# FFN rework in a list-scheduled four-layer hybrid kernel: normalisation moved before the transposes, Silu on ScalarE, weight differences formed by accumulating DMAs, one more chunk in the token phase, scheduler costs adjusted

A Trainium2 kernel in Tile, reviewed for correctness before it was run.

## The reference

~~~python
import jax
import jax.numpy as jnp
from jax import lax
import numpy as np
D_MODEL = 1024
BATCH = 1
SEQ = 256
DEPTH = 4
N_MIXERS = 3
D_FF = 2816
NORM_EPS = 1e-6
N_SUBLAYER_NORMS = 6
SWA_HEADS = 16
SWA_KV_HEADS = 4
SWA_GROUP = SWA_HEADS // SWA_KV_HEADS
SWA_HEAD_DIM = 64
SWA_WINDOW = 128
SWA_BLOCK = 128
GLA_HEADS = 4
GLA_DK = D_MODEL // 2
GLA_DV = D_MODEL
GLA_DK_HEAD = GLA_DK // GLA_HEADS
GLA_DV_HEAD = GLA_DV // GLA_HEADS
GLA_GATE_RANK = 16
GLA_GATE_TEMP = 16.0
GLA_CHUNK = 64
GLA_NORM_EPS = 1e-5
RWKV_HEAD_SIZE = 64
RWKV_HEADS = D_MODEL // RWKV_HEAD_SIZE
RWKV_DECAY_LORA = 64
RWKV_AAA_LORA = 64
RWKV_GATE_LORA = 160
RWKV_LNX_EPS = 64e-5
RWKV_N_SHIFT = 6
N_SWA_LAYERS = (DEPTH + 2) // 3
N_GLA_LAYERS = (DEPTH + 1) // 3
N_RWKV_LAYERS = DEPTH // 3
kernel_name = 'hybrid_swa_gla_rwkv7_macaron'
def rmsnorm(x, g, eps=NORM_EPS):
    xf = x.astype(jnp.float32)
    y = xf * lax.rsqrt(jnp.mean(xf * xf, axis=-1, keepdims=True) + eps)
    return (y * g.astype(jnp.float32)).astype(x.dtype)
def swiglu(x, w_in, w_out):
    gate, up = jnp.split(x @ w_in, 2, axis=-1)
    return (jax.nn.silu(gate) * up) @ w_out
def swa_attention(x, w_qkv, b_qkv, sinks, w_o, b_o):
    bsz, seq, _ = x.shape
    nb = seq // SWA_BLOCK
    qkv = x @ w_qkv + b_qkv
    q, k, v = jnp.split(qkv, [SWA_HEADS * SWA_HEAD_DIM, (SWA_HEADS + SWA_KV_HEADS) * SWA_HEAD_DIM], axis=-1)
    q = q.reshape(bsz, nb, SWA_BLOCK, SWA_KV_HEADS, SWA_GROUP, SWA_HEAD_DIM)
    k = k.reshape(bsz, nb, SWA_BLOCK, SWA_KV_HEADS, SWA_HEAD_DIM)
    v = v.reshape(bsz, nb, SWA_BLOCK, SWA_KV_HEADS, SWA_HEAD_DIM)
    def with_prev(t):
        prev = jnp.concatenate([jnp.zeros_like(t[:, :1]), t[:, :-1]], axis=1)
        return jnp.concatenate([prev, t], axis=2)
    kb, vb = with_prev(k), with_prev(v)
    scores = jnp.einsum('bnqhgd,bnkhd->bnhgqk', q, kb).astype(jnp.float32) * (SWA_HEAD_DIM ** -0.5)
    q_rel = jnp.arange(SWA_BLOCK)[:, None] + SWA_BLOCK
    k_rel = jnp.arange(2 * SWA_BLOCK)[None, :]
    dist = q_rel - k_rel
    band = (dist >= 0) & (dist < SWA_WINDOW)
    has_prev = (jnp.arange(nb) > 0)[:, None, None] | (k_rel >= SWA_BLOCK)[None]
    valid = band[None] & has_prev
    scores = jnp.where(valid[None, :, None, None], scores, -jnp.inf)
    sink = sinks.astype(jnp.float32).reshape(SWA_KV_HEADS, SWA_GROUP)[None, None, :, :, None, None]
    sink = jnp.broadcast_to(sink, scores.shape[:-1] + (1,))
    probs = jax.nn.softmax(jnp.concatenate([scores, sink], axis=-1), axis=-1)[..., :-1]
    out = jnp.einsum('bnhgqk,bnkhd->bnqhgd', probs.astype(vb.dtype), vb)
    return out.reshape(bsz, seq, SWA_HEADS * SWA_HEAD_DIM) @ w_o + b_o
def gla_attention(x, w_in, w_gate2, b_gate, norm_g, w_o):
    bsz, seq, _ = x.shape
    nc = seq // GLA_CHUNK
    splits = [GLA_DK, 2 * GLA_DK, 2 * GLA_DK + GLA_DV, 2 * GLA_DK + 2 * GLA_DV]
    q, k, v, g_out, g_low = jnp.split(x @ w_in, splits, axis=-1)
    log_alpha = jax.nn.log_sigmoid((g_low @ w_gate2 + b_gate).astype(jnp.float32)) / GLA_GATE_TEMP
    def to_chunks(t, d):
        t = t.astype(jnp.float32).reshape(bsz, nc, GLA_CHUNK, GLA_HEADS, d)
        return t.transpose(1, 0, 3, 2, 4)
    qc = to_chunks(q, GLA_DK_HEAD) * (GLA_DK_HEAD ** -0.5)
    kc = to_chunks(k, GLA_DK_HEAD)
    vc = to_chunks(v, GLA_DV_HEAD)
    gc = to_chunks(log_alpha, GLA_DK_HEAD)
    causal = jnp.tril(jnp.ones((GLA_CHUNK, GLA_CHUNK), dtype=bool))[None, None, :, :, None]
    def chunk_step(state, inp):
        q_t, k_t, v_t, g_t = inp
        b = jnp.cumsum(g_t, axis=2)
        o_inter = jnp.einsum('bhik,bhkv->bhiv', q_t * jnp.exp(b), state)
        rel = jnp.where(causal, b[:, :, :, None, :] - b[:, :, None, :, :], -jnp.inf)
        scores = jnp.einsum('bhik,bhjk,bhijk->bhij', q_t, k_t, jnp.exp(rel))
        o_intra = jnp.einsum('bhij,bhjv->bhiv', scores, v_t)
        b_last = b[:, :, -1:, :]
        state = (state * jnp.exp(b_last[:, :, 0, :])[..., None]
                 + jnp.einsum('bhjk,bhjv->bhkv', k_t * jnp.exp(b_last - b), v_t))
        return state, o_inter + o_intra
    state0 = jnp.zeros((bsz, GLA_HEADS, GLA_DK_HEAD, GLA_DV_HEAD), jnp.float32)
    _, o = lax.scan(chunk_step, state0, (qc, kc, vc, gc))
    o = o.transpose(1, 0, 3, 2, 4).reshape(bsz, seq, GLA_HEADS, GLA_DV_HEAD)
    o = rmsnorm(o, norm_g, GLA_NORM_EPS).reshape(bsz, seq, GLA_DV)
    o = (o * jax.nn.silu(g_out.astype(jnp.float32))).astype(x.dtype)
    return o @ w_o
def rwkv7_time_mix(x, mu, w_rkv, w0, w1, w2, a0, a1, a2, g1, g2, k_k, k_a, r_k, lnx_g, lnx_b, w_o):
    bsz, seq, _ = x.shape
    H, N = RWKV_HEADS, RWKV_HEAD_SIZE
    f32 = jnp.float32
    xx = jnp.pad(x, ((0, 0), (1, 0), (0, 0)))[:, :-1] - x
    xr, xw, xk, xv, xa, xg = (x + xx * mu[i] for i in range(RWKV_N_SHIFT))
    r = xr @ w_rkv[0]
    k = xk @ w_rkv[1]
    v = xv @ w_rkv[2]
    w = -jax.nn.softplus(-(w0 + jnp.tanh(xw @ w1) @ w2).astype(f32)) - 0.5
    decay = jnp.exp(-jnp.exp(w))
    a = jax.nn.sigmoid((a0 + (xa @ a1) @ a2).astype(f32))
    g = jax.nn.sigmoid(xg @ g1) @ g2
    kk = (k * k_k).astype(f32).reshape(bsz, seq, H, N)
    kk = kk / jnp.maximum(jnp.sqrt(jnp.sum(kk * kk, axis=-1, keepdims=True)), 1e-12)
    k = k.astype(f32) * (1.0 + (a - 1.0) * k_a.astype(f32))
    def heads(t):
        return t.astype(f32).reshape(bsz, seq, H, N)
    r_h, k_h, v_h, a_h, w_h = heads(r), heads(k), heads(v), heads(a), heads(decay)
    tm = lambda t: t.transpose(1, 0, 2, 3)
    xs = (tm(r_h), tm(w_h), tm(k_h), tm(v_h), tm(-kk), tm(kk * a_h))
    def step(state, inp):
        r_t, w_t, k_t, v_t, a_t, b_t = inp
        sa = jnp.einsum('bhij,bhj->bhi', state, a_t)
        state = (state * w_t[:, :, None, :] + sa[..., None] * b_t[:, :, None, :]
                 + v_t[..., None] * k_t[:, :, None, :])
        return state, jnp.einsum('bhij,bhj->bhi', state, r_t)
    _, y = lax.scan(step, jnp.zeros((bsz, H, N, N), f32), xs)
    y = y.transpose(1, 0, 2, 3)
    mean = jnp.mean(y, axis=-1, keepdims=True)
    var = jnp.mean(jnp.square(y - mean), axis=-1, keepdims=True)
    y = ((y - mean) * lax.rsqrt(var + RWKV_LNX_EPS)).reshape(bsz, seq, D_MODEL)
    y = y * lnx_g.astype(f32) + lnx_b.astype(f32)
    bonus = jnp.sum(r_h * k_h * r_k.astype(f32), axis=-1, keepdims=True) * v_h
    y = y + bonus.reshape(bsz, seq, D_MODEL)
    return (y * g.astype(f32)).astype(x.dtype) @ w_o
def setup_inputs(seed: int = 0) -> dict:
    key = jax.random.key(seed)
    ks = iter(list(jax.random.split(key, 32)))
    def nrm(shape, scale):
        return jax.random.normal(next(ks), shape, jnp.float32) * scale
    nA, nB, nC = N_SWA_LAYERS, N_GLA_LAYERS, N_RWKV_LAYERS
    qkv_w = (SWA_HEADS + 2 * SWA_KV_HEADS) * SWA_HEAD_DIM
    gla_in_w = 2 * GLA_DK + 2 * GLA_DV + GLA_GATE_RANK
    D = D_MODEL
    return {
        'x': nrm((BATCH, SEQ, D), 1.0),
        'norm_g': 1.0 + nrm((DEPTH, N_SUBLAYER_NORMS, D), 0.02),
        'ffn_w_in': nrm((DEPTH, 2, D, 2 * D_FF), D ** -0.5),
        'ffn_w_out': nrm((DEPTH, 2, D_FF, D), D_FF ** -0.5),
        'swa_w_qkv': nrm((nA, D, qkv_w), D ** -0.5),
        'swa_b_qkv': nrm((nA, qkv_w), 0.02),
        'swa_sinks': nrm((nA, SWA_HEADS), 1.0),
        'swa_w_o': nrm((nA, SWA_HEADS * SWA_HEAD_DIM, D), (SWA_HEADS * SWA_HEAD_DIM) ** -0.5),
        'swa_b_o': nrm((nA, D), 0.02),
        'gla_w_in': nrm((nB, D, gla_in_w), D ** -0.5),
        'gla_w_gate2': nrm((nB, GLA_GATE_RANK, GLA_DK), GLA_GATE_RANK ** -0.5),
        'gla_b_gate': nrm((nB, GLA_DK), 0.1),
        'gla_norm_g': 1.0 + nrm((nB, GLA_DV_HEAD), 0.02),
        'gla_w_o': nrm((nB, GLA_DV, D), GLA_DV ** -0.5),
        'rwkv_mu': jax.random.uniform(next(ks), (nC, RWKV_N_SHIFT, D), jnp.float32),
        'rwkv_w_rkv': nrm((nC, 3, D, D), D ** -0.5),
        'rwkv_w0': jax.random.uniform(next(ks), (nC, D), jnp.float32, -6.0, -1.0),
        'rwkv_w1': nrm((nC, D, RWKV_DECAY_LORA), D ** -0.5),
        'rwkv_w2': nrm((nC, RWKV_DECAY_LORA, D), 0.1 * RWKV_DECAY_LORA ** -0.5),
        'rwkv_a0': nrm((nC, D), 0.1),
        'rwkv_a1': nrm((nC, D, RWKV_AAA_LORA), D ** -0.5),
        'rwkv_a2': nrm((nC, RWKV_AAA_LORA, D), 0.1 * RWKV_AAA_LORA ** -0.5),
        'rwkv_g1': nrm((nC, D, RWKV_GATE_LORA), D ** -0.5),
        'rwkv_g2': nrm((nC, RWKV_GATE_LORA, D), RWKV_GATE_LORA ** -0.5),
        'rwkv_k_k': 0.85 + nrm((nC, D), 0.02),
        'rwkv_k_a': 1.0 + nrm((nC, D), 0.02),
        'rwkv_r_k': nrm((nC, RWKV_HEADS, RWKV_HEAD_SIZE), 0.1),
        'rwkv_lnx_g': 1.0 + nrm((nC, D), 0.02),
        'rwkv_lnx_b': nrm((nC, D), 0.02),
        'rwkv_w_o': nrm((nC, D, D), D ** -0.5),
    }
def reference(x, norm_g, ffn_w_in, ffn_w_out,
              swa_w_qkv, swa_b_qkv, swa_sinks, swa_w_o, swa_b_o,
              gla_w_in, gla_w_gate2, gla_b_gate, gla_norm_g, gla_w_o,
              rwkv_mu, rwkv_w_rkv, rwkv_w0, rwkv_w1, rwkv_w2, rwkv_a0, rwkv_a1, rwkv_a2,
              rwkv_g1, rwkv_g2, rwkv_k_k, rwkv_k_a, rwkv_r_k, rwkv_lnx_g, rwkv_lnx_b, rwkv_w_o):
    h = x
    for layer in range(DEPTH):
        g = norm_g[layer]
        ff = swiglu(rmsnorm(h, g[0]), ffn_w_in[layer, 0], ffn_w_out[layer, 0])
        h = h + 0.5 * rmsnorm(ff, g[1])
        u = rmsnorm(h, g[2])
        kind = layer % N_MIXERS
        j = layer // N_MIXERS
        if kind == 0:
            m = swa_attention(u, swa_w_qkv[j], swa_b_qkv[j], swa_sinks[j], swa_w_o[j], swa_b_o[j])
        elif kind == 1:
            m = gla_attention(u, gla_w_in[j], gla_w_gate2[j], gla_b_gate[j], gla_norm_g[j], gla_w_o[j])
        else:
            m = rwkv7_time_mix(u, rwkv_mu[j], rwkv_w_rkv[j], rwkv_w0[j], rwkv_w1[j], rwkv_w2[j],
                               rwkv_a0[j], rwkv_a1[j], rwkv_a2[j], rwkv_g1[j], rwkv_g2[j],
                               rwkv_k_k[j], rwkv_k_a[j], rwkv_r_k[j], rwkv_lnx_g[j], rwkv_lnx_b[j],
                               rwkv_w_o[j])
        h = h + rmsnorm(m, g[3])
        ff = swiglu(rmsnorm(h, g[4]), ffn_w_in[layer, 1], ffn_w_out[layer, 1])
        h = h + 0.5 * rmsnorm(ff, g[5])
    return h
_first_inputs = setup_inputs
def setup_inputs(seed=0):
    import zlib
    import numpy as np
    out = dict(_first_inputs(seed))
    spreads = {}
    factors = {'gla_norm_g': 4.259,
     'rwkv_w1': 8.0,
     'rwkv_w2': 8.0,
     'rwkv_a0': 2.763,
     'rwkv_a1': 2.829,
     'rwkv_a2': 2.827,
     'rwkv_k_k': 5.155,
     'rwkv_k_a': 3.871,
     'rwkv_lnx_g': 6.654,
     'rwkv_lnx_b': 4.131}
    for name, (base, spread) in spreads.items():
        noise = np.random.default_rng([zlib.crc32(name.encode()), seed]).standard_normal(out[name].shape)
        drawn = base * np.exp(spread * noise) if base else spread * noise
        out[name] = jnp.asarray(drawn.astype(out[name].dtype))
    for name, factor in factors.items():
        out[name] = (out[name] * factor).astype(out[name].dtype)
    return out
_narrow_inputs = setup_inputs
def setup_inputs(seed=0):
    out = dict(_narrow_inputs(seed))
    wider = {'gla_norm_g': 4.69, 'rwkv_k_k': 7.34, 'rwkv_lnx_g': 7.24, 'rwkv_lnx_b': 7.29}
    for name, times in wider.items():
        mean = out[name].mean()
        out[name] = (mean + times * (out[name] - mean)).astype(out[name].dtype)
    return out
_drawn_inputs = setup_inputs
def setup_inputs(seed=0):
    import zlib
    import numpy as np
    out = dict(_drawn_inputs(seed))
    spreads = {}
    factors = {}
    for name, (base, spread) in spreads.items():
        noise = np.random.default_rng([zlib.crc32(name.encode()), seed]).standard_normal(out[name].shape)
        drawn = base * np.exp(spread * noise) if base else spread * noise
        out[name] = jnp.asarray(drawn.astype(out[name].dtype))
    for name, factor in factors.items():
        out[name] = (out[name] * factor).astype(out[name].dtype)
    return out
~~~

## The kernel before

This version passed the check below.

Parts that the change does not touch are left out, as marked.

~~~python
import bisect
from itertools import zip_longest
from contextlib import ExitStack, contextmanager
import numpy as np
import concourse.bass as bass
import concourse.tile as tile
from concourse import mybir
from concourse._compat import with_exitstack
F32 = mybir.dt.float32
F32R = mybir.dt.float32r
I32 = mybir.dt.int32
BF16 = mybir.dt.bfloat16
AF = mybir.ActivationFunctionType
ALU = mybir.AluOpType
AX = mybir.AxisListType
PSUM = bass.MemoryType.PSUM
P = 128
D = 1024
KD = D // P
DFF = 2816
CH = 256
NCH = DFF // CH
NT = 2
EPS = 1e-6
LEVELS = (64, 32, 16, 8, 4, 2, 1)
# ... lines 26 to 46 left out
class Virtual:
# ... lines 48 to 54 left out
    def at(self, slot):
# ... lines 56 to 67 left out
        if len(self.shape) == 3:
            x = x.rearrange("p (a b) -> p a b", a=self.shape[1])
        elif len(self.shape) == 4:
            x = x.rearrange("p (a b c) -> p a b c", a=self.shape[1], b=self.shape[2])
        return x
class Slots:
    def __init__(self, pool, name, width, n, pattern):
        self.pool, self.name, self.width, self.n, self.pattern, self.count = pool, name, width, n, pattern, 0
    def place(self, i, dt):
        self.count += 1
        w = self.width * (2 if dt == BF16 else 1)
        return self.pool.tile([P, w], dt, tag=f"{self.name}{i}", name=f"{self.name}{i}_{self.count}")
class Op:
    __slots__ = ("eng", "calls", "key", "deps", "users", "cost", "lat", "tiles", "pos", "start",
                 "end", "ready", "prio", "window", "table", "half", "fill")
class Engine:
    def __init__(self, rec, name):
        self._rec, self._name = rec, name
    def __getattr__(self, fn):
        return lambda *a, **k: self._rec.add(self._name, fn, a, k)
ENGINES = ("tensor", "vector", "scalar", "gpsimd", "sync")
LAT = {"tensor": {"tensor": 0.0, "vector": 197.0, "scalar": 197.0, "gpsimd": 197.0, "sync": 200.0},
       "vector": {"tensor": 233.0, "vector": 127.0, "scalar": 130.0, "gpsimd": 155.0, "sync": 200.0},
       "scalar": {"tensor": 270.0, "vector": 152.0, "scalar": 143.0, "gpsimd": 180.0, "sync": 200.0},
       "gpsimd": {"tensor": 220.0, "vector": 60.0, "scalar": 100.0, "gpsimd": 122.0, "sync": 200.0},
       "sync": {"tensor": 0.0, "vector": 0.0, "scalar": 0.0, "gpsimd": 0.0, "sync": 0.0}}
TICK = 10240 / 3
WARM = 3060.0
HALF = 120.0
TURN = 3000.0
FILL = 300.0
READ = 130.0
SLACK = 300.0
URGENT = 3000.0
START = 900.0
HORIZON = 150000.0
BACKLOG = 3000.0
SPLIT_LEAD = 6000.0
WIDE = 1.0
SPLIT_WINDOW = 24000.0
LOAD_WINDOW = 24000.0
LAG = 16000.0
NEAR = 4000.0
STEPS = 5, 3
DEFER = 16000.0
MID = 16000.0
OLD = 2
WARMUP = 9
LATE = 6000.0
TAIL = 4
AHEAD = 8000.0
RESERVE = 16
class Recorder:
    def __init__(self, nc, classes):
        self.nc, self.classes = nc, classes
        self.ops = []
        self.tiles = []
        self.filler = None
        self.base, self.pe, self.rate, self.shift, self.kind, self.span = 0.0, 0.0, 1, 0.0, None, 0.0
        self.joined, self.open = None, False
        for e in ENGINES:
            setattr(self, e, Engine(self, e))
# ... lines 130 to 134 left out
    def together(self):
        self.joined, self.open = None, True
        yield
        self.joined, self.open = None, False
    def fixed(self, place, shape, dt=F32):
        return Virtual(None, shape, dt, Slots(None, None, None, 1, place))
    @staticmethod
    def region(ap):
# ... lines 143 to 152 left out
        return p0, p0 + pn, m
    def add(self, eng, fn, args, kw):
        op, first = self.joined, False
        if op is None:
            op, first = Op(), True
            op.eng, op.calls = eng, []
            op.deps, op.users, op.tiles = set(), [], []
            op.window, op.table, op.half, op.fill = None, None, False, 0
            op.cost, op.lat, op.key = 0.0, 0.0, 0.0
            op.pos = len(self.ops)
# ... lines 163 to 168 left out
        out = None
        for i, (k, v) in enumerate([(None, x) for x in args] + list(kw.items())):
            if isinstance(v, Virtual):
                v = v[:]
            if not isinstance(v, View):
                continue
            ap = v.at(0)
            w = i == 0 or k in ("accum_out", "out")
            if w and out is None:
                out = ap
            acc.append((v.tile, w, ap))
        for tile, w, ap in acc:
# ... lines 181 to 184 left out
            for e in tile.log:
                o, ow, q0, q1, qm = e
                if o == op.pos or not (w or ow) or q1 <= p0 or p1 <= q0 or not (m & qm):
                    keep.append(e)
                    continue
                op.deps.add(o)
                if not (w and p0 <= q0 and q1 <= p1 and (m & qm) == qm):
                    keep.append(e)
            keep.append((op.pos, w, p0, p1, m))
            tile.log = keep
            if w and eng == "tensor":
                if tile.group not in (None, op.pos):
                    op.deps.add(tile.group)
                tile.group = op.pos
            if tile not in op.tiles:
                op.tiles.append(tile)
                tile.uses.append(op.pos)
        op.deps.discard(op.pos)
        cost, lat = self.price(op, fn, args, kw, out, [(t.kind, a) for t, _, a in acc])
        op.cost, op.lat = op.cost + cost, op.lat + lat
        for d in op.deps - before:
# ... lines 206 to 208 left out
        op.key = max([op.key] + [self.ops[d].key for d in op.deps])
        if self.kind is None:
            op.prio = op.key
        elif self.kind == "near":
            op.prio, op.window = op.key, NEAR
        elif self.kind == "load":
            op.prio, op.window = op.key, LOAD_WINDOW * (WIDE if self.rate > 1 else 1.0)
        else:
            op.prio, op.window = op.key - SPLIT_LEAD, SPLIT_WINDOW * (WIDE if self.rate > 1 else 1.0)
        if eng == "tensor":
            self.pe += cost
    def price(self, op, fn, args, kw, out, acc):
        if op.eng == "sync":
            return 60.0, acc[0][1].nbytes() / 340.0
        size = lambda a: a.free_size()
        n = max(size(a) for _, a in acc) if fn == "tensor_reduce" else size(out)
        psum = any(k == "ps" for k, _ in acc)
        column = sum(isinstance(x, (View, Virtual)) for x in [kw.get("scale"), kw.get("bias")] + list(args[2:4]))
        if op.eng == "tensor":
            if fn == "transpose":
                return 109.0, 2 * n
            k = acc[1][1].partition_size() / P
            if acc[1][1].dtype == F32R:
                return (4.0 + n * 0.4453 if n >= 256 else 107.0 + n * 0.83), n * k
            if out.partition_size() <= 64 or k == 0.5:
                op.half = True
                size = max(116.0, n * 1.82) if out.partition_size() <= 64 else max(224.0, n * 1.82)
                return size * (0.5 if self.open else 1.0), 2 * n * k
            return max(224.0, n * 1.82), 4 * n * k
        if op.eng == "scalar":
            c = (51 if acc[1][0] == "ps" else 94) + 0.833 * n
            c += 93 * column + 93 * ("accum_out" in kw)
            f = args[2]
            op.table = "ln" if f == AF.Ln else None if f in (AF.Copy, AF.Identity, AF.Square, AF.Abs) else "exp"
            return c, 0.0
        if op.eng == "vector":
            if fn == "scalar_tensor_tensor" and not isinstance(args[2], float):
                column = 1
            else:
                column = int(fn == "tensor_scalar" and not isinstance(args[2], float))
            fast = fn in ("tensor_copy", "tensor_scalar") and not psum
            return 70 + 60 * column + (0.52 if fast else 1.04) * n, 0.0
        if fn == "tensor_tensor":
            return 300 + 165.0 * n if args[3] == ALU.pow else 120 + 1.1 * n, 0.0
        if fn == "tensor_copy":
            return 60 + 3.57 * n, 0.0
        if fn == "memset":
            return 36 + 0.42 * n, 0.0
        return 165 + 0.8 * n + 9 * (n / out.shape[-1]), 0.0
    def occupancy(self, rank):
        n = len(self.ops)
        occ = {k: np.zeros(n + 1, np.int64) for k in self.classes}
        for t in self.tiles:
            if t.uses and t.kind in occ:
                r = [rank[i] for i in t.uses]
                t.first, t.left = min(r), len(t.uses)
                occ[t.kind][t.first] += 1
                occ[t.kind][max(r) + 1] -= 1
        return {k: np.cumsum(v) for k, v in occ.items()}
    def schedule(self):
        ops, n = self.ops, len(self.ops)
# ... lines 270 to 273 left out
        occ = self.occupancy(rank)
        bufs = {k: v.n for k, v in self.classes.items()}
        for k in bufs:
            if occ[k].max() > bufs[k]:
                w = order[min(int(occ[k].argmax()), n - 1)]
                raise RuntimeError(f"{k}: {occ[k].max()} slots at {ops[w].key} {ops[w].calls[0][0]}, {bufs[k]} there")
        free = {k: [(0.0, i) for i in range(b)] for k, b in bufs.items()}
        cand = {e: [] for e in ENGINES}
        clock = dict.fromkeys(ENGINES, START)
        cols = []
        dma, table, half, front, done = 0.0, "exp", False, 0, [False] * n
        left = [len(o.deps) for o in ops]
        for i, o in enumerate(ops):
            o.ready = 0.0
            if not left[i]:
                bisect.insort(cand[o.eng], (o.prio, i))
        best, dirty = {}, set(ENGINES)
        result = []
        while len(result) < n:
            now = ops[order[front]].key
            for e in dirty:
                b, least, blocked = None, 0.0, False
                for p, i in cand[e]:
                    if p > now + HORIZON:
                        blocked = True
                        break
                    o = ops[i]
                    if o.window is not None and o.key > now + o.window:
                        blocked = True
                        continue
                    s = max(clock[e], o.ready)
                    if e == "sync":
                        s = max(s, dma - BACKLOG)
                    elif e == "tensor" and half != o.half and o.key > now + TURN:
                        s = max(s, clock[e] + HALF)
                    elif o.table is not None and o.table != table:
                        s += 1300.0
                    wait = SLACK if o.window is not None and e != "sync" and o.key > now + URGENT else 0.0
                    if b is not None and s + wait >= least:
                        continue
                    need = {}
                    for t in o.tiles:
                        if t.reader is not None and t.reader[0] != e:
                            s = max(s, t.reader[1] + READ)
                        if t.slot is None and t.kind is not None:
                            f = free[t.kind]
                            j = need[t.kind] = need.get(t.kind, -1) + 1
                            keep = RESERVE if t.kind == "m2" and o.window is not None and o.key > now + AHEAD else 0
                            if j + keep >= len(f) or (t.first > front and occ[t.kind][front:t.first].max() + j >= bufs[t.kind]):
                                s = None
                                break
                            s = max(s, f[j][0])
                    if s is None:
                        blocked = True
                        continue
                    if b is None or s + wait < least:
                        b, least = (s, p, i), s + wait
                        if least <= clock[e]:
                            break
                best[e] = (b, blocked)
            s, p, i = min((b for b, _ in best.values() if b is not None), default=(None,) * 3)
            if i is None:
                raise RuntimeError("no call can be made")
            o = ops[i]
            e = o.eng
            dirty = {e}
            since = None
            for t in o.tiles:
                if t.slot is None and t.kind is not None:
                    f = free[t.kind]
                    since, t.slot = f.pop(0)
                    if t.first > front:
                        occ[t.kind][front:t.first] += 1
                    dirty.update(x for x in ENGINES if best[x][0] is not None)
            if o.table is not None:
                table = o.table
            d = o.cost
            if e == "tensor":
                if half != o.half:
                    s = max(s, clock[e] + HALF)
                tick = int(s / TICK)
                while len(cols) <= tick:
                    cols.append(0.0)
                slow = 2 if not tick or cols[tick - 1] < WARM else 1
                d *= slow
                cols[tick] += o.lat
                if since is not None and self.filler is not None:
                    since = max(since, clock[e])
                    o.fill = max(0, int((s - since - FILL) / (214.0 * slow)))
                    for x in range(o.fill):
                        cols[int((since + 214.0 * slow * x) / TICK)] += 512.0
                half = o.half
            clock[e] = s + d
            o.start, o.end = s, s + d
            if e == "sync":
                dma = max(dma, s) + o.lat
                o.end = dma + 2000.0
            result.append(i)
            done[i] = True
            cand[e].remove((o.prio, i))
            freed = False
            for t in o.tiles:
                t.free_at = max(t.free_at, o.end + 200.0)
                if t.kind == "ps" and e != "tensor":
                    t.reader = e, o.end
                t.left -= 1
                if not t.left and t.kind in free:
                    bisect.insort(free[t.kind], (t.free_at, t.slot))
                    freed = True
            for u in o.users:
                x = ops[u]
                x.ready = max(x.ready, o.end + LAT[e][x.eng])
                left[u] -= 1
                if not left[u]:
                    bisect.insort(cand[x.eng], (x.prio, u))
                    dirty.add(x.eng)
            moved = False
            while front < n and done[order[front]]:
                front += 1
                moved = True
            if freed or moved:
                dirty.update(x for x in ENGINES if best[x][1])
        self.span = max(clock.values())
        return result
    def emit(self):
        fix = lambda v: (v[:] if isinstance(v, Virtual) else v).at(None) if isinstance(v, (View, Virtual)) else v
        for i in self.schedule():
            o = self.ops[i]
            for _ in range(o.fill):
                x = fix(self.filler)
                self.nc.tensor.matmul(fix(o.tiles[0][:, :P]), lhsT=x, rhs=x, start=True, stop=True)
            for fn, args, kw in o.calls:
                getattr(getattr(self.nc, o.eng), fn)(*[fix(v) for v in args], **{k: fix(v) for k, v in kw.items()})
class Weight:
    def __init__(self, hi, lo):
        self.hi, self.lo = hi, lo
SLOTS = {"m2": (512, 87), "hf": (256, 14), "q": (128, 7), "ti": (16, 12), "ps": (512, 8)}
class Trunk:
    def __init__(self, ctx, tc, a):
        self.a = a
        pool = lambda name, **kw: ctx.enter_context(tc.tile_pool(name=name, bufs=1, **kw))
        with tc.tile_pool(name="patterns", bufs=1) as scratch:
            patterns = {k: scratch.tile([P, w], F32, tag=k, name=f"pattern_{k}") for k, (w, _) in SLOTS.items()}
        const, slots, psum = pool("const"), pool("slots"), pool("psum", space=PSUM)
        classes = {}
        for k, (w, n) in SLOTS.items():
            classes[k] = Slots(psum if k == "ps" else slots, k, w, n, patterns[k])
        self.nc = Recorder(tc.nc, classes)
# ... lines 422 to 424 left out
    def fixed(self, shape, tag, dt=F32):
# ... lines 426 to 430 left out
        return self.nc.fixed(self.const.tile([P, n], F32, tag=tag, name=tag), shape, dt)
    def psum(self):
        return self.nc.tile("ps", [P, 512])
    def m2(self, shape=None, dt=F32):
        return self.nc.tile("m2", shape or [P, 512], dt)
    def pair(self, shape=None, dt=F32):
        return [self.m2(shape, dt) for _ in range(2)]
    def hf(self, shape, dt=F32):
        return self.nc.tile("hf", shape, dt)
    def q(self, shape, dt=F32):
        return self.nc.tile("q", shape, dt)
    def ti(self, shape):
        return self.nc.tile("ti", shape)
# ... lines 444 to 447 left out
    def setup(self):
        nc, a = self.nc, self.a
        self.h = [self.fixed([P, D], f"h{t}") for t in range(NT)]
        def load(t):
            for j in range(2):
                nc.sync.dma_start(self.h[t][:, j * 512:(j + 1) * 512], a["x"][0, t * P:(t + 1) * P, j * 512:(j + 1) * 512])
# ... lines 454 to 488 left out
    def level(self, w, m):
# ... lines 490 to 495 left out
        return w
    def weight(self, src, view=None, n=512):
        nc = self.nc
        w, hi, lo = self.m2(), self.m2(dt=F32R), self.m2(dt=F32R)
# ... lines 500 to 520 left out
    def xk(u, k):
        return tuple(x[k // 4][:, k % 4, :] for x in u)
    def col(self, n, scale, k):
        return self.gT[scale][:, k, n:n + 1]
    def project(self, u, key, src, out, cols=512):
        for k in range(KD):
            w = self.once((key, k), lambda: self.weight(src[:, k, :], None, cols))
            self.mm3(out, self.xk(u, k), (w.hi, w.lo), k == 0, k == KD - 1)
    def project_out(self, u, key, src, out):
        for k in range(KD):
            for i in range(2):
                w = self.once((key, k, i), lambda: self.weight(src[:, k, i * 512:(i + 1) * 512]))
                self.mm3(out[i][:], self.xk(u, k), (w.hi, w.lo), k == 0, k == KD - 1)
    def rsqrt(self, ssq, add, n=1):
# ... lines 535 to 538 left out
        return r
    def meansq(self, t):
        nc = self.nc
        s, r = self.ti([P, 2]), self.ti([P, 16])
# ... lines 543 to 546 left out
        return r
    def rstd(self, t):
        r = self.meansq(t)
        self.nc.gpsimd.tensor_tensor(r[:, :1], r[:, :1], self.nhalf[:, :1], ALU.pow)
# ... lines 551 to 553 left out
    def split_evac(self, j, dst, val, part=slice(0, 4)):
# ... lines 555 to 557 left out
        nc.vector.tensor_tensor(lo, val, hi, ALU.subtract)
    def transpose4(self, src):
        p = self.psum()
        for i in range(4):
            self.nc.tensor.transpose(p[:, i * P:(i + 1) * P], src[:, i * P:(i + 1) * P], self.ident[:])
        return p[:].rearrange("p (k n) -> p k n", k=4)
    def split_T(self, t, src):
        u = self.new_uT(t)
        for j in range(2):
            self.split_evac(j, u, self.transpose4(src[j]))
        return u
    def split_gain(self, x, hi, lo, n, scale, k):
        nc, g = self.nc, self.col(n, scale, k)
        nc.scalar.activation(hi, x, AF.Copy, scale=g)
        nc.vector.scalar_tensor_tensor(lo, x, g, hi, ALU.mult, ALU.subtract)
    def prenorm(self, t, n):
        u = self.new_uT(t)
        for j in range(2):
            v = self.transpose4(self.h[t][:, j * 512:(j + 1) * 512])
            for k in range(4):
                self.split_gain(v[:, k, :], u[0][j][:, k, :], u[1][j][:, k, :], n, 32, 4 * j + k)
        return u, self.rstd(t)
    def row(self, src, mul=1.0):
        r = []
        for j in range(src.shape[1] // 512):
            g = self.m2()
            self.nc.kind = "load"
            self.nc.sync.dma_start(g[:], src[:, j * 512:(j + 1) * 512].partition_broadcast(P))
            self.nc.kind = "split"
            if mul != 1.0:
                self.nc.vector.tensor_scalar(g[:], g[:], float(mul), None, ALU.mult)
# ... lines 589 to 591 left out
    def gain(self, n, mul):
        return self.row(self.a["norm_g"][n // 6, n % 6:n % 6 + 1, :], mul)
    def postnorm(self, t, src, g, eps=D * EPS):
        nc = self.nc
        s = self.ti([P, 2])
        q = self.junk
        h, tmp = self.h[t], self.pair()
        for j in range(2):
            nc.scalar.activation(q[:, j * 512:(j + 1) * 512], src[j], AF.Square, accum_out=s[:, j:j + 1])
            nc.vector.tensor_tensor(tmp[j][:], src[j], g[j][:], ALU.mult)
        r = self.ti([P, 16])
        nc.vector.scalar_tensor_tensor(r[:, :1], s[:, :1], eps, s[:, 1:], ALU.add, ALU.add)
        nc.gpsimd.tensor_tensor(r[:, :1], r[:, :1], self.nhalf[:, :1], ALU.pow)
        for j in range(2):
            c = slice(j * 512, (j + 1) * 512)
            nc.vector.scalar_tensor_tensor(h[:, c], tmp[j][:], r[:, :1], h[:, c], ALU.mult, ALU.add)
    @staticmethod
    def halves(x):
        return [x[:, :512], x[:, 512:]]
    def ffn_prenorm(self, t, uh, ul, n):
        nc = self.nc
        for j in range(2):
            v = self.transpose4(self.h[t][:, j * 512:(j + 1) * 512])
            for k in range(4):
                i = 2 * j + k // 2
                self.split_gain(v[:, k, :], uh[i][:, k % 2, t, :], ul[i][:, k % 2, t, :], n, 16, 4 * j + k)
        r, eps = self.meansq(t), self.ti([P, 1])
        nc.vector.tensor_scalar(eps[:], r[:, :1], D * EPS / 4, None, ALU.mult)
        nc.gpsimd.tensor_tensor(r[:, :1], r[:, :1], self.nhalf[:, :1], ALU.pow)
        return r, eps
    def ffn(self, l, f, start):
        nc = self.nc
        w_in = self.a["ffn_w_in"][l, f].rearrange("(k p) (two n) -> p k two n", p=P, two=2)
        w_out = self.a["ffn_w_out"][l, f].rearrange("(k p) n -> p k n", p=P)
        n0 = 6 * l + 4 * f
        uh, ul = ([self.m2([P, 2, NT, P], F32R) for _ in range(4)] for _ in "hl")
        GT = nc.vector.tensor_tensor
        def load_in(c, k):
            return self.once(("ffn", l, f, c, k), lambda: self.weight(
                w_in[:, k, :, c * CH:(c + 1) * CH], lambda x: x.rearrange("p (s n) -> p s n", s=2)))
        def load_half(c, j, k):
            cols = slice(c * CH + j * P, c * CH + (j + 1) * P)
            return self.weight([w_in[:, k + i, :, cols] for i in range(2)],
                               lambda x: [x[:, i * CH:(i + 1) * CH].rearrange("p (s n) -> p s n", s=2) for i in range(2)])
        def split(x, dt):
            hi, lo = dt(), dt()
            nc.scalar.activation(hi[:], x, AF.Copy)
            nc.vector.tensor_tensor(lo[:], x, hi[:], ALU.subtract)
            return hi, lo
        def weights(c):
            b = {}
            nc.kind = "load"
            for j in range(2):
                for i in range(2):
                    w = b[2 - j, i + 1] = self.m2()
                    nc.sync.dma_start(w[:], w_out[:, 2 * c + j, i * 512:(i + 1) * 512])
            nc.kind = "split"
            T = {n: self.m2() for n in (1, 2, 3, 4)}
            for n, x, y in ((1, b[1, 2], b[1, 1]), (2, b[2, 2], T[1]), (4, b[2, 1], T[2]), (3, b[2, 2], b[1, 2])):
                GT(T[n][:], x[:], y[:], ALU.subtract)
            r = {n: split(w[:], lambda: self.m2(dt=F32R)) for n, w in (
                (1, b[1, 1]), (2, b[2, 1]), (3, b[2, 2]), (5, T[1]), (6, T[2]), (7, T[3]), (4, T[4]))}
            nc.kind = None
            return r
        def hidden(th):
            a12, a22, a11, a21 = (th[:, j, t, :] for j in range(2) for t in range(NT))
            S = self.m2([P, 4, P])
            s = [None] + [S[:, n, :] for n in range(4)]
            GT(s[1], a21, a22, ALU.add)
            GT(s[2], s[1], a11, ALU.subtract)
            GT(s[3], a11, a21, ALU.subtract)
            GT(s[4], a12, s[2], ALU.subtract)
            three = th[:].rearrange("p j t n -> p (j t) n")[:, :3]
            x = split(three, lambda: self.m2([P, 3, P], F32R))
            y = split(S[:], lambda: self.m2([P, 4, P], F32R))
            return {n: tuple(v[:, m, :] for v in z) for n, z, m in (
                (1, x, 2), (2, x, 0), (4, x, 1), (5, y, 0), (6, y, 1), (7, y, 2), (3, y, 3))}
        acc = {n: self.psum() for n in range(1, 8)}
        def products(c, which):
            w, x = wt[c], hid[c]
            for n in which:
                self.mm3(acc[n][:], x[n], tuple(v[:] for v in w[n]), c == 0, c == NCH - 1)
        def tokens(t, c):
            p = self.psum()
            for k in range(KD):
                w = load_in(c, k)
                self.mm3(p[:], (uh[k // 2][:, k % 2, t, :], ul[k // 2][:, k % 2, t, :]), (w.hi, w.lo), k == 0, k == KD - 1)
            gate, up = p[:, :CH], p[:, CH:]
            th = self.hf([P, CH])
            nc.scalar.activation(th[:], gate, AF.Tanh, scale=rs[t][:, :1])
            nc.vector.scalar_tensor_tensor(th[:], th[:], 1.0, gate, ALU.add, ALU.mult)
            nc.vector.scalar_tensor_tensor(th[:], up, rs[t][:, :1], th[:], ALU.mult, ALU.mult)
            q = self.psum()
            for j in range(2):
                nc.tensor.transpose(q[:, j * P:(j + 1) * P], th[:, j * P:(j + 1) * P], self.ident[:])
            nc.scalar.activation(ths[c][:, :, t, :], q[:, :CH].rearrange("p (j n) -> p j n", j=2), AF.Copy)
        rs, eps, row = [None] * NT, [None] * NT, self.m2()
        ths = {c: self.m2([P, 2, NT, P]) for c in range(NCH)}
        wt, hid = {}, {}
        nc.rate = 2
        for t in range(NT):
            nc.base, nc.pe = start + t * LAG, 0.0
            rs[t], eps[t] = self.ffn_prenorm(t, uh, ul, n0)
            for c in range(OLD):
                tokens(t, c)
            dg = self.q([P, P])
            nc.vector.tensor_scalar(dg[:], self.ident[:], rs[t][:, :1], None, ALU.mult)
            p = self.psum()
            nc.tensor.matmul(p[:, :P], lhsT=self.ones[:], rhs=dg[:], start=True, stop=True)
            nc.scalar.activation(row[:, t * P:(t + 1) * P], p[:, :P], AF.Copy)
        nc.base, nc.pe, nc.rate = start + 2 * nc.pe + MID, 0.0, 1
        N = NT * P
        FIRST, SECOND = (1, 6, 5, 2), (3, 7, 4)
        for c in range(OLD):
            wt[c], hid[c] = weights(c), hidden(ths[c])
            if c < OLD - 1:
                products(c, FIRST + SECOND)
        todo = list(range(OLD - 1, NCH))
        for c in range(OLD, NCH):
            for j in range(2):
                p, half = self.psum(), {}
                for s in range(2):
                    for k in range(KD):
                        if k % 2 == 0 and s == 0:
                            half[k // 2] = load_half(c, j, k)
                        w, n = half[k // 2], (k % 2 * 2 + s) * P
                        self.mm3(p[:, s * N:(s + 1) * N], (w.hi[:, n:n + P], w.lo[:, n:n + P]),
                                 (uh[k // 2][:, k % 2], ul[k // 2][:, k % 2]), k == 0, k == KD - 1)
                sg, th, up = self.hf([P, N]), self.hf([P, N]), self.hf([P, N])
                nc.vector.tensor_tensor(sg[:], p[:, :N], row[:, :N], ALU.mult)
                nc.scalar.activation(up[:], p[:, N:], AF.Copy)
                nc.scalar.activation(th[:], sg[:], AF.Tanh)
                nc.vector.scalar_tensor_tensor(th[:], th[:], 1.0, sg[:], ALU.add, ALU.mult)
                nc.vector.tensor_tensor(ths[c][:, j].rearrange("p t n -> p (t n)"), up[:], th[:], ALU.mult)
                if j == 1:
                    wt[c] = weights(c)
                    hid[c] = hidden(ths[c])
                products(todo[0], (FIRST, SECOND if todo[0] < NCH - TAIL else SECOND[:1])[j])
            todo.pop(0)
        g = self.gain(n0 + 1, 16.0)
        for n in FIRST + SECOND[:1]:
            for c in todo:
                products(c, (n,))
        end = nc.base + nc.pe
        s1, u2, u4 = self.m2(), self.m2(), self.m2()
        c1, c2 = self.pair(), self.pair()
        TT = nc.vector.tensor_tensor
        nc.scalar.activation(s1[:], acc[1][:], AF.Copy)
        TT(u2[:], s1[:], acc[6][:], ALU.add)
        TT(u4[:], u2[:], acc[5][:], ALU.add)
        TT(c1[0][:], s1[:], acc[2][:], ALU.add)
        TT(c1[1][:], u4[:], acc[3][:], ALU.add)
        self.postnorm(0, [x[:] for x in c1], g, eps[0][:, :1])
        nc.base, nc.pe, nc.shift = end, 0.0, LATE
        for n in SECOND[1:]:
            for c in range(NCH - TAIL, NCH):
                products(c, (n,))
        TT(u2[:], u2[:], acc[7][:], ALU.add)
        TT(c2[1][:], u4[:], acc[7][:], ALU.add)
        TT(c2[0][:], u2[:], acc[4][:], ALU.add)
        self.postnorm(1, [x[:] for x in c2], g, eps[1][:, :1])
        nc.shift = 0.0
        return end
    def swa(self, t, l, _):
        nc, a, i = self.nc, self.a, l // 3
        sh = lambda n, f: self.once(("swa", l, n), f)
        u, rs = self.prenorm(t, 6 * l + 2)
        bias = sh("b", lambda: self.row(a["swa_b_qkv"][i:i + 1, :]))
        def load_sink():
            s = self.ti([P, 16])
            nc.sync.dma_start(s[:], a["swa_sinks"][i:i + 1, :].partition_broadcast(P))
            return s
        sink = sh("s", load_sink)
# ... lines 765 to 768 left out
        def head_group(g, sc, po):
            s = self.m2([P, 4, P])
            for j in range(2):
# ... lines 772 to 776 left out
                else:
                    nc.vector.tensor_tensor(s[:, c], sc[0][j], self.neg[:].unsqueeze(1).to_broadcast([P, 2, P]), ALU.add)
            m = self.ti([P, 4])
            nc.vector.tensor_reduce(m[:], s[:], AX.X, ALU.max)
            sk = sink[:, 4 * g:4 * g + 4].rearrange("p (j i) -> p i j", j=2)
            ij = lambda x: x[:].rearrange("p (i j) -> p i j", i=2)
            nc.vector.tensor_tensor(ij(m), ij(m), sk, ALU.max)
            nm = self.ti([P, 4])
            nc.vector.tensor_scalar(nm[:], m[:], -1.0, None, ALU.mult)
            den = self.ti([P, 4])
            for j in range(4):
                nc.scalar.activation(s[:, j, :], s[:, j, :], AF.Exp, bias=nm[:, j:j + 1], accum_out=den[:, j:j + 1])
            es = self.ti([P, 4])
            nc.vector.tensor_tensor(ij(es), sk, ij(nm), ALU.add)
            nc.scalar.activation(es[:], es[:], AF.Exp)
# ... lines 792 to 795 left out
            for j in range(4):
                nc.tensor.transpose(p[:, j * P:(j + 1) * P], s[:, j, :], self.ident[:])
            p4 = p[:].rearrange("p (g n) -> p g n", g=4)
            pc = self.m2([P, 4, P])
# ... lines 800 to 858 left out
    def gla(self, t, l, _):
# ... lines 860 to 890 left out
        T = {}
# ... lines 892 to 898 left out
        def decay():
# ... lines 900 to 913 left out
            B = self.m2([P, 4, P])
# ... lines 915 to 918 left out
        A = self.m2([P, 4, P])
        st = {}
        def inner():
            qT = transposed(st["q"])
            kT = transposed(st["k"])
            B = T["B"]
# ... lines 925 to 957 left out
        def output(qT, kT):
            B = T["B"]
# ... lines 960 to 967 left out
            else:
# ... lines 969 to 975 left out
                X = self.m2([P, 4, P])
                nc.scalar.activation(X[:], h4(p), AF.Copy)
                pair = [(A, v), (X, v0)]
            for half in range(2):
# ... lines 980 to 988 left out
                for j in range(2):
                    c = slice(j * 256, (j + 1) * 256)
                    nc.vector.scalar_tensor_tensor(sg[half][:, c], po[:, c], r[:, j:j + 1], sg[half][:, c], ALU.mult, ALU.mult)
        def gate(p, j, c):
            n = c.stop - c.start
            th = self.m2()[:, :n]
# ... lines 995 to 1049 left out
    def rwkv(self, t, l, _):
        nc, a, i = self.nc, self.a, l // 3
        sh = lambda n, f: self.once(("rwkv", l, n), f)
        A = lambda n: a["rwkv_" + n][i]
# ... lines 1054 to 1108 left out
        G = (1, 4)[t]
# ... lines 1110 to 1211 left out
    def rwkv_unit(self, t, l, j, rkv, hw, hg, wa2, g2, cst, out):
# ... lines 1213 to 1218 left out
        TT, STT, TS = nc.vector.tensor_tensor, nc.vector.scalar_tensor_tensor, nc.vector.tensor_scalar
        ACT = nc.scalar.activation
        def row(n):
            g = self.m2()
            s = a["rwkv_" + n]
# ... lines 1224 to 1236 left out
        DEC = 0.5 * 2.718281828459045 ** -0.5
# ... lines 1238 to 1319 left out
        for m in reversed(LEVELS[:-1]):
# ... lines 1321 to 1343 left out
            T = self.hf([P, 4, 64])
# ... lines 1345 to 1349 left out
            YL = self.m2([P, 4, 2, 64])
# ... lines 1351 to 1370 left out
        AK = pairs(0, 1)
# ... lines 1372 to 1381 left out
        R = self.m2()
# ... lines 1383 to 1393 left out
        AB = pairs(1, 0)
        if t:
            H = self.shared["rwkv", l, "state", j]
            HB = self.m2([P, 4, 2, 64])
# ... lines 1398 to 1410 left out
        U = self.m2()
# ... lines 1412 to 1415 left out
        RK = pairs(1, 1)
        if t < NT - 1:
# ... lines 1418 to 1425 left out
            H = self.hf([P, 4, 64])
# ... lines 1427 to 1474 left out
PLAN = []
for _l in range(4):
    PLAN += [("ffn", _l, 0), (("swa", "gla", "rwkv")[_l % 3], _l, 0), ("ffn", _l, 1)]
_INS = ["x", "norm_g", "ffn_w_in", "ffn_w_out", "swa_w_qkv", "swa_b_qkv", "swa_sinks", "swa_w_o", "swa_b_o",
# ... lines 1479 to 1481 left out
_OUTS = [((1, 256, 1024), "float32")]
# ... lines 1483 to 1486 left out
def kernel(**inputs):
# ... lines 1488 to 1494 left out
    for name in _INS:
        a = _np.ascontiguousarray(inputs[name])
        arrays[f"in_{name}_dram"] = a
        args.append(nc.dram_tensor(f"in_{name}_dram", a.shape, _mybir.dt.from_np(a.dtype), kind="ExternalInput").ap())
    for i, (shape, dtype) in enumerate(_OUTS):
        dt = _mybir.dt.from_np(_np.dtype(dtype))
        args.append(nc.dram_tensor(f"out_{i}_dram", shape, dt, kind="ExternalOutput").ap())
# ... lines 1502 to 1506 left out
~~~

## The change

The change takes work off VectorE in the FFN. The activations are scaled by their reciprocal RMS before the transposes, so later stages need neither a per-token scale nor a scaled epsilon. Later chunks then use a single `Silu` and one multiply. Two of the four Winograd weight differences are formed by a negating ScalarE copy followed by a GpSimd DMA that adds the other block from DRAM. The recorder's cost model learns about GpSimd DMAs and the Silu table, and `OLD` rises to 3.

~~~diff
--- before.py
+++ after.py
@@ -110,9 +110,9 @@
 NEAR = 4000.0
 STEPS = 5, 3
 DEFER = 16000.0
 MID = 16000.0
-OLD = 2
+OLD = 3
 WARMUP = 9
 LATE = 6000.0
 TAIL = 4
 AHEAD = 8000.0
@@ -217,10 +217,10 @@
             op.prio, op.window = op.key - SPLIT_LEAD, SPLIT_WINDOW * (WIDE if self.rate > 1 else 1.0)
         if eng == "tensor":
             self.pe += cost
     def price(self, op, fn, args, kw, out, acc):
-        if op.eng == "sync":
-            return 60.0, acc[0][1].nbytes() / 340.0
+        if fn == "dma_start":
+            return (60.0, acc[0][1].nbytes() / 300.0) if op.eng == "sync" else (900.0, acc[0][1].nbytes() / 160.0)
         size = lambda a: a.free_size()
         n = max(size(a) for _, a in acc) if fn == "tensor_reduce" else size(out)
         psum = any(k == "ps" for k, _ in acc)
         column = sum(isinstance(x, (View, Virtual)) for x in [kw.get("scale"), kw.get("bias")] + list(args[2:4]))
@@ -238,9 +238,9 @@
         if op.eng == "scalar":
             c = (51 if acc[1][0] == "ps" else 94) + 0.833 * n
             c += 93 * column + 93 * ("accum_out" in kw)
             f = args[2]
-            op.table = "ln" if f == AF.Ln else None if f in (AF.Copy, AF.Identity, AF.Square, AF.Abs) else "exp"
+            op.table = "ln" if f == AF.Ln else "silu" if f == AF.Silu else None if f in (AF.Copy, AF.Identity, AF.Square, AF.Abs) else "exp"
             return c, 0.0
         if op.eng == "vector":
             if fn == "scalar_tensor_tensor" and not isinstance(args[2], float):
                 column = 1
@@ -305,9 +305,9 @@
                     if e == "sync":
                         s = max(s, dma - BACKLOG)
                     elif e == "tensor" and half != o.half and o.key > now + TURN:
                         s = max(s, clock[e] + HALF)
-                    elif o.table is not None and o.table != table:
+                    elif o.table is not None and o.table != table and "silu" not in (o.table, table):
                         s += 1300.0
                     wait = SLACK if o.window is not None and e != "sync" and o.key > now + URGENT else 0.0
                     if b is not None and s + wait >= least:
                         continue
@@ -345,8 +345,10 @@
                     if t.first > front:
                         occ[t.kind][front:t.first] += 1
                     dirty.update(x for x in ENGINES if best[x][0] is not None)
             if o.table is not None:
+                if o.table != table and "silu" in (o.table, table):
+                    s += 1300.0
                 table = o.table
             d = o.cost
             if e == "tensor":
                 if half != o.half:
@@ -364,9 +366,9 @@
                         cols[int((since + 214.0 * slow * x) / TICK)] += 512.0
                 half = o.half
             clock[e] = s + d
             o.start, o.end = s, s + d
-            if e == "sync":
+            if o.calls[0][0] == "dma_start":
                 dma = max(dma, s) + o.lat
                 o.end = dma + 2000.0
             result.append(i)
             done[i] = True
@@ -608,25 +610,22 @@
     @staticmethod
     def halves(x):
         return [x[:, :512], x[:, 512:]]
     def ffn_prenorm(self, t, uh, ul, n):
-        nc = self.nc
+        r, hs = self.rstd(t), self.pair()
         for j in range(2):
-            v = self.transpose4(self.h[t][:, j * 512:(j + 1) * 512])
+            self.nc.vector.tensor_scalar(hs[j][:], self.h[t][:, j * 512:(j + 1) * 512], r[:, :1], None, ALU.mult)
+        for j in range(2):
+            v = self.transpose4(hs[j])
             for k in range(4):
                 i = 2 * j + k // 2
-                self.split_gain(v[:, k, :], uh[i][:, k % 2, t, :], ul[i][:, k % 2, t, :], n, 16, 4 * j + k)
-        r, eps = self.meansq(t), self.ti([P, 1])
-        nc.vector.tensor_scalar(eps[:], r[:, :1], D * EPS / 4, None, ALU.mult)
-        nc.gpsimd.tensor_tensor(r[:, :1], r[:, :1], self.nhalf[:, :1], ALU.pow)
-        return r, eps
+                self.split_gain(v[:, k, :], uh[i][:, k % 2, t, :], ul[i][:, k % 2, t, :], n, 32, 4 * j + k)
     def ffn(self, l, f, start):
         nc = self.nc
         w_in = self.a["ffn_w_in"][l, f].rearrange("(k p) (two n) -> p k two n", p=P, two=2)
         w_out = self.a["ffn_w_out"][l, f].rearrange("(k p) n -> p k n", p=P)
         n0 = 6 * l + 4 * f
         uh, ul = ([self.m2([P, 2, NT, P], F32R) for _ in range(4)] for _ in "hl")
-        GT = nc.vector.tensor_tensor
         def load_in(c, k):
             return self.once(("ffn", l, f, c, k), lambda: self.weight(
                 w_in[:, k, :, c * CH:(c + 1) * CH], lambda x: x.rearrange("p (s n) -> p s n", s=2)))
         def load_half(c, j, k):
@@ -638,30 +637,38 @@
             nc.scalar.activation(hi[:], x, AF.Copy)
             nc.vector.tensor_tensor(lo[:], x, hi[:], ALU.subtract)
             return hi, lo
         def weights(c):
-            b = {}
-            nc.kind = "load"
-            for j in range(2):
-                for i in range(2):
-                    w = b[2 - j, i + 1] = self.m2()
-                    nc.sync.dma_start(w[:], w_out[:, 2 * c + j, i * 512:(i + 1) * 512])
-            nc.kind = "split"
-            T = {n: self.m2() for n in (1, 2, 3, 4)}
-            for n, x, y in ((1, b[1, 2], b[1, 1]), (2, b[2, 2], T[1]), (4, b[2, 1], T[2]), (3, b[2, 2], b[1, 2])):
-                GT(T[n][:], x[:], y[:], ALU.subtract)
+            src = lambda j, i: w_out[:, 2 * c + 2 - j, (i - 1) * 512:i * 512]
+            T = {}
+            def load(j, i):
+                w = self.m2()
+                nc.kind = "load"
+                nc.sync.dma_start(w[:], src(j, i))
+                nc.kind = "split"
+                return w
+            def less(n, x, y, new=True):
+                T[n] = self.m2() if new else x
+                nc.scalar.activation(T[n][:], x[:], AF.Copy, scale=-1.0)
+                nc.gpsimd.dma_start(T[n][:], src(*y), accum_op=ALU.add)
+                return T[n]
+            b = {1: load(1, 1), 3: load(2, 2), 2: load(2, 1)}
+            less(5, b[1], (1, 2))
+            less(7, load(1, 2), (2, 2), False)
+            for n, x, y in ((6, b[3], T[5]), (4, b[2], None)):
+                T[n] = self.m2()
+                nc.vector.tensor_tensor(T[n][:], x[:], (y or T[6])[:], ALU.subtract)
             r = {n: split(w[:], lambda: self.m2(dt=F32R)) for n, w in (
-                (1, b[1, 1]), (2, b[2, 1]), (3, b[2, 2]), (5, T[1]), (6, T[2]), (7, T[3]), (4, T[4]))}
+                *b.items(), *T.items())}
             nc.kind = None
             return r
         def hidden(th):
             a12, a22, a11, a21 = (th[:, j, t, :] for j in range(2) for t in range(NT))
             S = self.m2([P, 4, P])
             s = [None] + [S[:, n, :] for n in range(4)]
-            GT(s[1], a21, a22, ALU.add)
-            GT(s[2], s[1], a11, ALU.subtract)
-            GT(s[3], a11, a21, ALU.subtract)
-            GT(s[4], a12, s[2], ALU.subtract)
+            for o, x, y, f in ((1, a21, a22, ALU.add), (3, a11, a21, ALU.subtract), (2, s[1], a11, ALU.subtract),
+                               (4, a12, s[2], ALU.subtract)):
+                nc.vector.tensor_tensor(s[o], x, y, f)
             three = th[:].rearrange("p j t n -> p (j t) n")[:, :3]
             x = split(three, lambda: self.m2([P, 3, P], F32R))
             y = split(S[:], lambda: self.m2([P, 4, P], F32R))
             return {n: tuple(v[:, m, :] for v in z) for n, z, m in (
@@ -677,29 +684,23 @@
                 w = load_in(c, k)
                 self.mm3(p[:], (uh[k // 2][:, k % 2, t, :], ul[k // 2][:, k % 2, t, :]), (w.hi, w.lo), k == 0, k == KD - 1)
             gate, up = p[:, :CH], p[:, CH:]
             th = self.hf([P, CH])
-            nc.scalar.activation(th[:], gate, AF.Tanh, scale=rs[t][:, :1])
+            nc.scalar.activation(th[:], gate, AF.Tanh, scale=0.5)
             nc.vector.scalar_tensor_tensor(th[:], th[:], 1.0, gate, ALU.add, ALU.mult)
-            nc.vector.scalar_tensor_tensor(th[:], up, rs[t][:, :1], th[:], ALU.mult, ALU.mult)
+            nc.vector.scalar_tensor_tensor(th[:], up, 0.5, th[:], ALU.mult, ALU.mult)
             q = self.psum()
             for j in range(2):
                 nc.tensor.transpose(q[:, j * P:(j + 1) * P], th[:, j * P:(j + 1) * P], self.ident[:])
             nc.scalar.activation(ths[c][:, :, t, :], q[:, :CH].rearrange("p (j n) -> p j n", j=2), AF.Copy)
-        rs, eps, row = [None] * NT, [None] * NT, self.m2()
         ths = {c: self.m2([P, 2, NT, P]) for c in range(NCH)}
         wt, hid = {}, {}
         nc.rate = 2
         for t in range(NT):
             nc.base, nc.pe = start + t * LAG, 0.0
-            rs[t], eps[t] = self.ffn_prenorm(t, uh, ul, n0)
+            self.ffn_prenorm(t, uh, ul, n0)
             for c in range(OLD):
                 tokens(t, c)
-            dg = self.q([P, P])
-            nc.vector.tensor_scalar(dg[:], self.ident[:], rs[t][:, :1], None, ALU.mult)
-            p = self.psum()
-            nc.tensor.matmul(p[:, :P], lhsT=self.ones[:], rhs=dg[:], start=True, stop=True)
-            nc.scalar.activation(row[:, t * P:(t + 1) * P], p[:, :P], AF.Copy)
         nc.base, nc.pe, nc.rate = start + 2 * nc.pe + MID, 0.0, 1
         N = NT * P
         FIRST, SECOND = (1, 6, 5, 2), (3, 7, 4)
         for c in range(OLD):
@@ -716,14 +717,11 @@
                             half[k // 2] = load_half(c, j, k)
                         w, n = half[k // 2], (k % 2 * 2 + s) * P
                         self.mm3(p[:, s * N:(s + 1) * N], (w.hi[:, n:n + P], w.lo[:, n:n + P]),
                                  (uh[k // 2][:, k % 2], ul[k // 2][:, k % 2]), k == 0, k == KD - 1)
-                sg, th, up = self.hf([P, N]), self.hf([P, N]), self.hf([P, N])
-                nc.vector.tensor_tensor(sg[:], p[:, :N], row[:, :N], ALU.mult)
-                nc.scalar.activation(up[:], p[:, N:], AF.Copy)
-                nc.scalar.activation(th[:], sg[:], AF.Tanh)
-                nc.vector.scalar_tensor_tensor(th[:], th[:], 1.0, sg[:], ALU.add, ALU.mult)
-                nc.vector.tensor_tensor(ths[c][:, j].rearrange("p t n -> p (t n)"), up[:], th[:], ALU.mult)
+                th = self.hf([P, N])
+                nc.scalar.activation(th[:], p[:, :N], AF.Silu)
+                nc.vector.tensor_tensor(ths[c][:, j].rearrange("p t n -> p (t n)"), p[:, N:], th[:], ALU.mult)
                 if j == 1:
                     wt[c] = weights(c)
                     hid[c] = hidden(ths[c])
                 products(todo[0], (FIRST, SECOND if todo[0] < NCH - TAIL else SECOND[:1])[j])
@@ -740,17 +738,17 @@
         TT(u2[:], s1[:], acc[6][:], ALU.add)
         TT(u4[:], u2[:], acc[5][:], ALU.add)
         TT(c1[0][:], s1[:], acc[2][:], ALU.add)
         TT(c1[1][:], u4[:], acc[3][:], ALU.add)
-        self.postnorm(0, [x[:] for x in c1], g, eps[0][:, :1])
+        self.postnorm(0, [x[:] for x in c1], g)
         nc.base, nc.pe, nc.shift = end, 0.0, LATE
         for n in SECOND[1:]:
             for c in range(NCH - TAIL, NCH):
                 products(c, (n,))
         TT(u2[:], u2[:], acc[7][:], ALU.add)
         TT(c2[1][:], u4[:], acc[7][:], ALU.add)
         TT(c2[0][:], u2[:], acc[4][:], ALU.add)
-        self.postnorm(1, [x[:] for x in c2], g, eps[1][:, :1])
+        self.postnorm(1, [x[:] for x in c2], g)
         nc.shift = 0.0
         return end
     def swa(self, t, l, _):
         nc, a, i = self.nc, self.a, l // 3
~~~

## The check

The check is the build for the chip, then a run in the instruction-level simulator with its race detector on. The run must end, and the outputs must be finite and agree with the reference within bounds. The ways it can end:

A. it passes
B. a data race: two accesses to the same memory (SBUF, PSUM or DRAM) that nothing orders, a PSUM bank conflict among them
C. a semaphore race: a wait that different increments can meet, or an increment or clear that is not ordered with a wait and can change what the wait sees
D. deadlock or hang: instructions wait on each other for ever, whether the build finds the cycle, the simulator stops, or the run times out
E. NaN or inf turns up in an output or on the way
F. wrong values: finite, but they differ from the reference by more than the check allows
G. a read of memory that was never written or still holds another tile's data, or an access out of bounds
H. the build refuses the kernel: no space, an operand or instruction that the hardware rules do not allow, or a check of the builder such as low-precision accumulation
I. the chip stops the program with an error

## The review, before the run

**Accumulating DMAs (least trusted place).** `less` writes `T[n]` with `activation(..., AF.Copy, scale=-1.0)`, then `nc.gpsimd.dma_start(T[n][:], src(*y), accum_op=ALU.add)`.
- Per-element accumulation is a GpSimd-queue feature by the Trainium skill's page "DMA: Bandwidth & Descriptors", so the issuing engine is right.
- The recorder sees argument 0 as a write. It therefore depends on the ScalarE write, and later readers depend on the DMA. Tile derives the real waits from the same tile accesses.
- No other access to that tile is in flight, and the destination is fully written first, so no NaN is added.
- Source and destination are both fp32 `[128, 512]`, so there is no cast.
- For `T[7]` the negation is in place over the loaded tile. It is elementwise with identical access patterns, ordered after the load.

**Winograd algebra.** `src(j, i)` selects row block `2c+2-j`, which matches the old `b[2-j, i+1]`.
- T5 = -b11 + b12 is the old T1.
- T7 = -b12 + b22 is the old T3.
- T6 = b22 - T5 is the old T2.
- T4 = b21 - T6 is the old T4.
- `y or T[6]` gets a tile object or `None`, and the dictionary already holds T[6] when it is read.
- `r` has keys 1, 3, 2, 5, 7, 6, 4, so all seven are present.
- `hidden` only swaps s2 and s3, and s2 still follows s1.

**Normalisation.** Previously u' = 16·g·h, and the output carried a factor 1/(2r), compensated by `D*EPS/4` times the mean-square term.
- Now `hs = h*r` and the gain is 32 = sqrt(1024), so u is the true RMS norm.
- `tokens` gives (1+tanh(gate/2))·gate·up·0.5 = silu·up.
- The chunk path gives Silu(gate)·up, the same scale.
- `postnorm` falls back to `D*EPS`, and the row gain of 16 (0.5·32) remains right.
- `gT[32]` is already indexed by raw norm number in `prenorm`.
- No shown use of `rs`, `eps`, `row`, `dg` or `GT` remains in `ffn`.

**Loop trips with OLD = 3.** Products 0 and 1 run up front and `todo` starts as 2..10.
- The loop c = 3..10 runs eight times and consumes 2..9, leaving chunk 10.
- Products 7 and 4 for chunks 7..10 run in the tail.
- Every `acc[n]` sees c = 0..10 in order, with start at 0 and stop at 10.
- `wt[2]` and `hid[2]` exist before their use at c = 3.

**PSUM.** Seven accumulators plus one rotating bank makes eight.
- The base shift `2*nc.pe + MID` still places the accumulators after the token phase, because `MID` equals `LAG`.
- Silu reads `p[:, :N]`. VectorE reads `p[:, N:]` only after it has `th`, so the two reads of one bank are ordered.
- The VectorE multiply has only one PSUM input.

**SBUF slots (87 of m2).** `weights` now allocates 4 loads + 3 new differences + 14 split tiles = 21, against 22 before. `row` is gone.
- The third chunk adds one `ths` tile and 16 shared weight slots in total.
- At rate 2 a token chunk spans about 11 µs of key and `LAG` is 16 µs. The window of shared weights is therefore about 24 slots, as before.
- If it did overflow, `schedule` would raise at build.
- Slots are reused only after all uses are issued, so the emitted order stays topological and GpSimd waits cannot close a cycle.

**Recorder.** `price` tests `fn == "dma_start"` before anything that assumes compute operands. `o.calls[0][0]` is the function name, as the error message already uses it. The Silu table penalty moves modelled times, and through them possibly the emitted order and the slots chosen, but it changes no recorded dependency.

**Residual doubts.** These are whether the build and simulator accept `Silu` and the accumulating DMA, and the unseen slot peak across sublayers. The silu-specific table costs and the GpSimd DMA costs suggest that both have been run.

Chances: A 0.80, B 0.03, C 0.01, D 0.02, E 0.01, F 0.04, G 0.01, H 0.07, I 0.01.

Forecast: A

## The result

The version passed the check. It also gave the right result on a Trainium2 chip.

## Which parts matter

Each of these was run through the same check:

- the change without its part at lines 114 to 222 (from `OLD = 2`) of the kernel before: passed the check

## Why

The version passed the check and gave the right result on a Trainium2 chip. The reasons below come from the code.

**Accumulating DMA.** `less` fills the tile with `nc.scalar.activation(T[n][:], x[:], AF.Copy, scale=-1.0)` and then adds the other block with `nc.gpsimd.dma_start(T[n][:], src(*y), accum_op=ALU.add)`.
- In `Recorder.add`, argument 0 counts as a write. The DMA overlaps the logged ScalarE write, so `op.deps.add(o)` orders it. The later subtraction and `split` depend on the DMA in the same way.
- That fixes the emission order. Tile then derives the semaphore waits from the same tile accesses.
- For `T[7]` the chain is load, in-place negation, accumulate, all on one tile, and each step touches the whole tile.
- Accumulating into a new tile without the negating copy first would have read unwritten bytes.
- Issuing this DMA from the sync queue would have broken the rule in the Trainium skill's "DMA: Bandwidth & Descriptors" that accumulation belongs to GpSimd.

**The differences.** With `src(j, i)` taking row block `2c+2-j`, T5 = b12 - b11, T7 = b22 - b12, T6 = b22 - T5 and T4 = b21 - T6. These equal the old T1, T3, T2 and T4. The list that makes T6 and T4 is built before `T[6]` exists, so the second entry carries `None` and `(y or T[6])` looks it up later. Swapping the two blocks in one `less` call would flip a sign and give finite wrong values.

**Scale.** The old hidden values carried 1/(2r), and the epsilon `D * EPS / 4` times the mean-square term compensated for it.
- Now `hs` is h·r, the gain is 32 = sqrt(1024), and the hidden value is silu(gate)·up in both phases: `scale=0.5` with the factor `0.5` in `tokens`, and `AF.Silu` in the later chunks.
- `postnorm` therefore uses its default `D*EPS`.
- Both phases feed the same seven accumulators, so a leftover factor in one phase would have mixed scales that the final norm cannot remove.

**Loop trips.** `todo` starts as 2..10. The eight trips c = 3..10 consume 2..9, and chunk 10 remains for the closing loops. Trip c uses `wt[c-1]` and `hid[c-1]`, set by the `OLD` loop for c = 3 and by the previous trip otherwise. Each `acc[n]` starts at chunk 0 and stops at chunk 10. Each accumulator is one whole bank, so a start clears no other group.

**PSUM reads.** The VectorE multiply reads `p[:, N:]` and `th`. It must wait for the Silu that read `p[:, :N]`, so the two engines do not read that bank together.

**What the runs settle.** Without the part at lines 114 to 222, so with `OLD = 2` and the old pricing of DMAs, the change also passed. Correctness therefore does not hang on the third token chunk or on the new DMA costs, and the remaining edits pass under that second setting too. No run shown removes the accumulating DMA, the Silu path or the new normalisation alone. The peak use of the 87 `m2` slots is not shown. The run only shows that the build did not refuse it.

## On a chip

The simulator need not have the chip's DMA completion timing. "ScalarE: Activation LUTs" in the Trainium skill says results come from fitted cubic tables, and the DMA page says nothing holds an accumulating DMA's bytes between its read and its write. The chip run closed this for the one result it reports, without showing error sizes.

## The review in hindsight

The forecast was right. The steps that decided it were following one tile through negate, accumulate and read, rebuilding T4 to T7 by substitution, and carrying the factor 1/(2r) through to `postnorm`.

Two steps were weaker. The slot account counts `weights` correctly at 21 against 22, but it omits the two `m2` tiles that `ffn_prenorm` now takes with `self.pair()` for each token tile. The "one `ths` tile" of the third chunk is live earlier rather than new, since `ths` holds one tile per chunk before and after. Its "about 24 slots" is an estimate and not a peak. What made this tolerable is the check it also named: `schedule` raises when `occ[k].max() > bufs[k]`, so an overflow could only be a build refusal.

The remark that the Silu and GpSimd DMA costs "suggest that both have been run" reads evidence into constants. A cost entry does not show that an instruction is accepted. For the accumulating DMA the skill's rule is the better ground.

## What to carry to other kernels

When a subtraction is replaced by a copy and an accumulating DMA, check that the DMA is issued from GpSimd, that the destination is fully written first, and that every reader is ordered after its completion. When a normalisation factor moves upstream, carry the scale symbolically through every path that feeds the same accumulator and on to the epsilon of the next norm. When a prologue count changes, recount the first and last trips against the work list and against the start and stop flags.
